# A change to a kernel

A Trainium2 kernel in raw Bass. Each change is traced through the code before it is run; then its result is given, and at the end why.

## The inputs

From the reference program:

~~~python
D_MODEL = 1024
BATCH = 1
SEQ = 1024
DEPTH = 1
CHUNK = 64
Q_BLOCK = 128
DIFF_HEADS = 4
DIFF_DH = 64
DIFF_QK_W = DIFF_HEADS * 2 * DIFF_DH
DIFF_V_W = DIFF_HEADS * 2 * DIFF_DH
GLA_HEADS = 4
GLA_DK = 64
GLA_DV = 128
GLA_QK_W = GLA_HEADS * GLA_DK
GLA_V_W = GLA_HEADS * GLA_DV
GLA_RANK = 16
GLA_GATE_NORM = 16.0
IN_WIDTHS = (DIFF_QK_W, DIFF_QK_W, DIFF_V_W,
             GLA_QK_W, GLA_QK_W, GLA_V_W, GLA_V_W, GLA_RANK,
             D_MODEL, D_MODEL)
IN_WIDTH = sum(IN_WIDTHS)
N_EXPERTS = 32
TOP_K = 4
D_FF = D_MODEL
SWIGLU_LIMIT = 7.0
SWIGLU_ALPHA = 1.702
MOE_BLOCK = 128
N_MOD = 6
EPS = 1e-6
kernel_name = 'hybrid_diffattn_gla_moe_block'
_drawn_inputs = setup_inputs
def setup_inputs(seed: int = 0) -> dict:
    key = jax.random.key(seed)
    ks = jax.random.split(key, 26)
    f32 = jnp.float32
    L, D, E, F = DEPTH, D_MODEL, N_EXPERTS, D_FF
    def nrm(k, shape, scale):
        return jax.random.normal(k, shape, f32) * scale
    return {
        'x': nrm(ks[0], (BATCH, SEQ, D), 1.0),
        'c': nrm(ks[1], (BATCH, D), 1.0),
        'w_ada': nrm(ks[2], (L, D, N_MOD * D), D ** -0.5),
        'b_ada': nrm(ks[3], (L, N_MOD * D), 0.02),
        'norm1_g': 1.0 + nrm(ks[4], (L, D), 0.1),
        'w_in': nrm(ks[5], (L, D, IN_WIDTH), D ** -0.5),
        'lambda_q1': nrm(ks[6], (L, DIFF_DH), 0.1),
        'lambda_k1': nrm(ks[7], (L, DIFF_DH), 0.1),
        'lambda_q2': nrm(ks[8], (L, DIFF_DH), 0.1),
        'lambda_k2': nrm(ks[9], (L, DIFF_DH), 0.1),
        'diff_norm_g': 1.0 + nrm(ks[10], (L, 2 * DIFF_DH), 0.1),
        'w_alpha_up': nrm(ks[11], (L, GLA_RANK, GLA_QK_W), GLA_RANK ** -0.5),
        'b_alpha': nrm(ks[12], (L, GLA_QK_W), 0.1),
        'gla_norm_g': 1.0 + nrm(ks[13], (L, GLA_DV), 0.1),
        'w_branch_diff': nrm(ks[14], (L, DIFF_V_W, D), DIFF_V_W ** -0.5),
        'w_branch_gla': nrm(ks[15], (L, GLA_V_W, D), GLA_V_W ** -0.5),
        'w_out': nrm(ks[16], (L, D, D), D ** -0.5),
        'norm2_g': 1.0 + nrm(ks[17], (L, D), 0.1),
        'w_router': nrm(ks[18], (L, D, E), D ** -0.5),
        'b_router': nrm(ks[19], (L, E), 0.01),
        'w_gate_up': nrm(ks[20], (L, E, D, 2 * F), D ** -0.5),
        'b_gate_up': nrm(ks[21], (L, E, 2 * F), 0.01),
        'w_down': nrm(ks[22], (L, E, F, D), F ** -0.5),
        'b_down': nrm(ks[23], (L, E, D), 0.01),
        'final_norm_g': 1.0 + nrm(ks[24], (D,), 0.1),
    }
def setup_inputs(seed=0):
    import zlib
    import numpy as np
    out = dict(_drawn_inputs(seed))
    spreads = {}
    factors = {'lambda_q1': 125.968,
     'lambda_k2': 142.472,
     'b_gate_up': 8.0,
     'b_down': 8.0,
     'lambda_k1': 5.047}
    for name, (base, spread) in spreads.items():
        noise = np.random.default_rng([zlib.crc32(name.encode()), seed]).standard_normal(out[name].shape)
        drawn = base * np.exp(spread * noise) if base else spread * noise
        out[name] = jnp.asarray(drawn.astype(out[name].dtype))
    for name, factor in factors.items():
        out[name] = (out[name] * factor).astype(out[name].dtype)
    return out
~~~

## The kernel

This version passes the check below. Parts that the changes do not touch are left out, as marked.

~~~python
import math
from contextlib import ExitStack
import concourse.bass as bass
from concourse import mybir
F32 = mybir.dt.float32
F32R = mybir.dt.float32r
I32 = mybir.dt.int32
U32 = mybir.dt.uint32
ALU = mybir.AluOpType
ACT = mybir.ActivationFunctionType
AX = mybir.AxisListType.X
P = 128
D = 1024
SEQ = 1024
KT = D // P
NT = SEQ // P
CHUNK = 64
HEADS = 4
DH = 64
DV = 128
RANK = 16
# ... lines 22 to 29 left out
N = 512
# ... lines 31 to 34 left out
LIST = SEQ
# ... lines 36 to 47 left out
    def __init__(self, eng, sem, base=0):
        self.eng, self.sem, self.base, self.n = eng, sem, base, 0
# ... lines 50 to 59 left out
def next_offset(nc):
    return -(-nc.sbuf_base // 32) * 32
# ... lines 62 to 65 left out
def phase_modulate(nc, m):
    sem, sb = m.sem, m.scoped
# ... lines 68 to 73 left out
    with ExitStack() as ctx:
# ... lines 75 to 78 left out
        part = sb(ctx, "part0", [P, 2, 2, N], F32)
# ... lines 80 to 141 left out
        def _(act):
# ... lines 143 to 159 left out
            for k in range(KT):
                act.wait_ge(turned, k + 1)
                act.activation(vt[:, k], pt[:, k % TURNED], ACT.Copy).then_inc(kept, 1)
            def high(k):
# ... lines 164 to 167 left out
                act.activation(m.hTH[:, k], vt[:, k], ACT.Copy).then_inc(hi_done, 1)
# ... lines 169 to 179 left out
        def _(pool):
# ... lines 181 to 188 left out
            pool.dma_start(m.lrT[RANK:RANK + 1, :], ones_row[:]).then_inc(ones_out, 16)
            pool.wait_ge(ones_out, 16)
        @block.vector
        def _(dve):
# ... lines 193 to 229 left out
            def low(k):
                dve.wait_ge(hi_done, k + 1)
                dve.tensor_tensor(m.hTL[:, k], vt[:, k], m.hTH[:, k].bitcast(F32), ALU.subtract).then_inc(lo_done, 1)
# ... lines 233 to 250 left out
        def _(pe):
# ... lines 252 to 259 left out
            def add_sums(h):
                pe.wait_ge(part_done, counts((h + 1) * KT)[1])
                for v in range(2):
                    for j in range(HALF):
                        ins = pe.matmul(pv[:, h, v * HALF + j:v * HALF + j + 1], part[:, h, v, j * P:(j + 1) * P], one[:], start=False, stop=(h == 1),
# ... lines 265 to 289 left out
def load_w_in(m, eng, q, done):
    w = m.w_in[0].rearrange("(k p) n -> p k n", p=P)
    eng.dma_start(m.win_raw[:, q % 2], w[:, :, W_IN_COLUMNS[q]:W_IN_COLUMNS[q] + N]).then_inc(done, 16)
UNITS = 8
CHUNKS = 6
SWISH = 3
def phase_project(nc, m):
    sem, sb = m.sem, m.scoped
    with ExitStack() as ctx:
        raw = m.win_raw
        wH = sb(ctx, "win_hi", [P, 2, KT, N], F32R)
        wL = sb(ctx, "win_lo", [P, 2, KT, N], F32R)
        outb = sb(ctx, "out_stage", [P, 4, N], F32)
        wada = sb(ctx, "wada_later", [P, 2, D], F32)
        part = sb(ctx, "part", [P, 2, D], F32)
        ones = sb(ctx, "ones_mod", [P, P], F32)
# ... lines 306 to 311 stand in the diff
        unit = sem("p_unit")
        evac = sem("p_evac")
# ... lines 314 to 328 left out
        def by_token(q):
            return q < 4
        @block.gpsimd
        def _(pool):
            for q in range(1, CHUNKS):
# ... lines 334 to 339 stand in the diff
                j, k = i // KT, i % KT
                sp.dma_start(wada[:, i % 2], m.w_ada[0, k * P:(k + 1) * P, (2 + j) * D:(3 + j) * D]).then_inc(wada_in[i % 2], 16)
# ... lines 342 to 345 left out
            for q in range(CHUNKS):
                for x in range(UNITS):
                    u = q * UNITS + x
# ... lines 349 to 355 left out
                    if by_token(q):
                        to = m.by_token[q, x * P:(x + 1) * P, :]
# ... lines 358 to 360 left out
            for i in range(4):
                sp.wait_ge(stored[i], 16 * 2 * CHUNKS)
        @block.scalar
        def _(act):
            def piece(q, k):
                if k == 0 and q:
                    act.wait_ge(raw_in[q % 2], 16 * ((q + 1) // 2))
                act.activation(wH[:, q % 2, k], raw[:, q % 2, k], ACT.Copy).then_inc(hi, 1)
            for k in range(KT):
                piece(0, k)
            for q in range(CHUNKS):
                for x in range(UNITS):
                    if q + 1 < CHUNKS:
                        if x == 0 and q:
                            act.wait_ge(unit, q * UNITS)
                        piece(q + 1, x)
                    act.wait_ge(unit, q * UNITS + x + 1)
# ... lines 378 to 380 left out
                        act.activation(outb[:, x % 4], ps[:, x % 4], ACT.Sigmoid).then_inc(sigm, 1)
                    else:
# ... lines 383 to 388 stand in the diff
                dve.wait_ge(hi, q * KT + k + 1)
                dve.tensor_tensor(wL[:, q % 2, k], raw[:, q % 2, k], wH[:, q % 2, k].bitcast(F32), ALU.subtract).then_inc(lo, 1)
            def vector_part(i):
                j, k = i // KT, i % KT
                dve.wait_ge(wada_in[i % 2], 16 * (i // 2 + 1))
                if k == 0:
                    ins = dve.tensor_scalar(part[:, j % 2], wada[:, i % 2], m.csil[:, k:k + 1], None, ALU.mult)
                else:
                    dve.wait_ge(part_done, i)
                    ins = dve.scalar_tensor_tensor(out=part[:, j % 2], in0=wada[:, i % 2], scalar=m.csil[:, k:k + 1], in1=part[:, j % 2], op0=ALU.mult, op1=ALU.add)
# ... lines 399 to 405 left out
            for q in range(CHUNKS):
                for x in range(UNITS):
                    u = q * UNITS + x
                    if q + 1 < CHUNKS:
# ... lines 410 to 414 left out
                            dve.wait_ge(bada_in, 32)
                        add_bias(u // KT - 1)
# ... lines 417 to 422 stand in the diff
        @block.tensor
        def _(pe):
            def broadcast(j):
# ... lines 426 to 428 left out
                for half in range(2):
                    ins = pe.matmul(pm[:, half], ones[:], part[:, j % 2, half * N:(half + 1) * N], start=True, stop=True)
                ins.then_inc(bcast_done, 1)
            pe.wait_ge(ones_set, 1)
            for q in range(CHUNKS):
                b = q % 2
                for x in range(UNITS):
                    u = q * UNITS + x
# ... lines 437 to 440 left out
                    for k in range(KT):
                        if x == 0:
                            pe.wait_ge(lo, q * KT + k + 1)
                        if by_token(q):
                            a = (m.hTH[:, k, x * P:(x + 1) * P], m.hTL[:, k, x * P:(x + 1) * P])
                            w = (wH[:, b, k], wL[:, b, k])
                        else:
                            mt, half = x // 2, x % 2
                            a = (wH[:, b, k, mt * P:(mt + 1) * P], wL[:, b, k, mt * P:(mt + 1) * P])
                            w = (m.hTH[:, k, half * N:(half + 1) * N], m.hTL[:, k, half * N:(half + 1) * N])
                        ins = three(pe, ps[:, x % 4], a, w, k == 0, k == KT - 1)
                    ins.then_inc(unit, 1)
def phase_attention(nc, m):
    sem, sb = m.sem, m.scoped
    G = 4
    with ExitStack() as ctx:
        raw = sb(ctx, "wg_raw", [P, KT, P], F32)
        wH = sb(ctx, "wg_hi", [P, 2, KT, P], F32R)
        wL = sb(ctx, "wg_lo", [P, 2, KT, P], F32R)
        qT = sb(ctx, "a_qT", [P, 2, SEQ], F32)
        kT = sb(ctx, "a_kT", [P, 2, SEQ], F32)
        vh = sb(ctx, "a_v", [P, 2, NT, DV], F32)
        bias = sb(ctx, "a_bias", [P, 2, SEQ], F32)
        lam = sb(ctx, "a_lam", [P, 8], F32)
# ... lines 465 to 469 left out
        at = sb(ctx, "a_at", [P, SEQ], F32)
# ... lines 471 to 474 left out
        rank_raw = sb(ctx, "wr_raw", [P, KT, RANK], F32)
        rank_hi = sb(ctx, "wr_hi", [P, KT, RANK], F32R)
        rank_lo = sb(ctx, "wr_lo", [P, KT, RANK], F32R)
# ... lines 478 to 483 left out
        on = at[:].rearrange("p (b j n) -> p b j n", b=2, j=G)
# ... lines 485 to 489 left out
        head_in = [sem(f"a_head_in{i}") for i in range(2)]
# ... lines 491 to 507 left out
        rstd = sem("a_rstd")
        normed = sem("a_normed")
# ... lines 510 to 515 stand in the diff
        gate_lo = sem("a_gate_lo")
        rank_hi_done = sem("a_rank_hi")
        rank_lo_done = sem("a_rank_lo")
        gate_done = sem("a_gate_done")
        gate_out = sem("a_gate_out")
        gate_stored = sem("a_gate_stored")
        block = ctx.enter_context(nc.Block())
        U = 2 * NT
        PAIRS = HEADS // 2
        GROUPS = 4 * N // P
# ... lines 526 to 540 stand in the diff
        @block.sync
        def _(sp):
# ... lines 543 to 550 stand in the diff
                    sp.wait_ge(pv, U * i + (b + 1) * NT)
# ... lines 552 to 560 stand in the diff
            w = m.w_in[0].rearrange("(k p) n -> p k n", p=P)
            def load(g):
# ... lines 563 to 585 stand in the diff
                        pool.dma_start(m.lrT[0:RANK, i0 * N:(i0 + 1) * N], outb[0:RANK]).then_inc(gate_stored, 16)
            pool.wait_ge(gate_stored, 16 * PAIRS * PAIR_TILES)
        def of(b, i):
            return b * NT + i
        @block.tensor
        def _(pe):
            def score_of(i0, b, i):
# ... lines 593 to 599 stand in the diff
                    for c in range(0, L, N):
                        w = min(N, L - c)
                        ins = pe.matmul(pS[:, p, c:c + w], qT[r, b, i * P:(i + 1) * P], kT[r, b, c:c + w], start=True, stop=True)
                    ins.then_inc(score, 1)
            def turn_of(i0, b, i):
# ... lines 605 to 607 left out
                for c in range(i + 1):
                    ins = pe.transpose(pT[:, c * P:(c + 1) * P], at[:, c * P:(c + 1) * P], m.ident[:])
                ins.then_inc(turned, 1)
            def value_of(i0, b, i):
                u = of(b, i) + U * i0
                pe.wait_ge(aT_done, u + 2)
# ... lines 614 to 619 stand in the diff
            def gate_part(i0, k_, part):
                x = tile_at(i0, k_)
                u = gate_of(i0, k_)
                g, half = u // 2, u % 2
                if part == 0:
                    pe.wait_ge(gate_lo, g + 1)
                    pe.wait_ge(gate_out, x)
                for k in range(part * KT // 2, (part + 1) * KT // 2):
                    cols = slice(half * N, (half + 1) * N)
                    ins = three(pe, pG[:], (wH[:, g % 2, k], wL[:, g % 2, k]), (m.hTH[:, k, cols], m.hTL[:, k, cols]), k == 0, k == KT - 1)
                if part:
# ... lines 631 to 637 stand in the diff
                ins.then_inc(gate_done, 1)
            def turn_out(i0, g):
                pe.wait_ge(normed, U // G * i0 + g + 1)
                pe.wait_ge(lo, U // G * i0 + g + 1)
# ... lines 642 to 644 left out
            pe.sem_inc(biased, 2)
            pe.sem_inc(kept_done, 1)
# ... lines 647 to 674 stand in the diff
        def _(dve):
            v = Count(dve, vec)
# ... lines 677 to 688 left out
            def lambda_ready():
                v = Count(dve, lam_ready)
                dve.wait_ge(lame_done, 1)
# ... lines 692 to 697 stand in the diff
                                  wH[:, g % 2].bitcast(F32).rearrange("p k n -> p (k n)"), ALU.subtract).then_inc(gate_lo, 1)
            def rank_low():
                dve.wait_ge(rank_hi_done, 1)
                dve.tensor_tensor(rank_lo[:], rank_raw[:], rank_hi[:].bitcast(F32), ALU.subtract).then_inc(rank_lo_done, 1)
            start = v.n
            def body(i0):
# ... lines 704 to 715 left out
                def mix_of(b, i):
# ... lines 717 to 723 left out
                    v.step(dve.tensor_scalar(at[:, 0:L], pr[:, s, 0, 0:L], ri[:, s, 0:1], None, ALU.mult))
                    dve.scalar_tensor_tensor(out=at[:, 0:L], in0=pr[:, s, 1, 0:L], scalar=ri[:, s, 1:2], in1=at[:, 0:L],
# ... lines 726 to 730 left out
                def norm_of(g):
                    dve.wait_ge(rstd, i0 + 1)
                    dve.wait_ge(turned_o, U // G * i0 + g + 1)
                    units = slice(g * G, (g + 1) * G)
                    dve.tensor_tensor(on[:, g % 2], kept[:, units], nrm[:, 2, units].unsqueeze(2).to_broadcast([P, G, DV]), ALU.mult).then_inc(normed, 1)
                def low_of(g):
                    dve.wait_ge(hi, U // G * i0 + g + 1)
                    per = NT // G
                    at_ = (slice(None), 2 * i0 + g // per, slice(g % per * G * P, (g % per + 1) * G * P))
                    dve.scalar_tensor_tensor(out=m.aTL[at_], in0=pQ[:].rearrange("p j n -> p (j n)"), scalar=m.cols[:, 0:1],
                                             in1=m.aTH[at_].bitcast(F32), op0=ALU.mult, op1=ALU.subtract).then_inc(lo, 1)
                seq = [(b, i) for b in range(2) for i in range(NT)]
                def low_behind(k):
                    u = gate_of(i0, k)
                    if u % 2 and u // 2 + 1 < GROUPS:
                        gate_low(u // 2 + 1)
                for n in range(U + 1):
# ... lines 748 to 751 left out
                    if n >= 2:
                        keep(*seq[n - 2])
# ... lines 754 to 773 stand in the diff
            head_pairs(dve, body)
# ... lines 775 to 795 stand in the diff
            def body(i0):
                def exp_of(b, i):
# ... lines 798 to 804 left out
                def copy_of(b, i):
# ... lines 806 to 808 left out
                    act.activation(aT[:, 0:(i + 1) * P], pT[:, 0:(i + 1) * P], ACT.Copy).then_inc(aT_done, 1)
# ... lines 810 to 814 left out
                def high_of(g):
                    act.wait_ge(turned_o, U // G * i0 + g + 3)
                    per = NT // G
# ... lines 818 to 823 stand in the diff
                    if n < U:
                        exp_of(*seq[n])
                    if i0 == 0 and n == 0:
                        act.wait_ge(lam_done, 4)
# ... lines 828 to 837 stand in the diff
                square_of(*seq[U - 1])
                act.wait_ge(sumsq, U * i0 + U + 1)
# ... lines 840 to 851 stand in the diff
def phase_gla(nc, m):
    sem, sb = m.sem, m.scoped
    HALF = NT // 2
    with ExitStack() as ctx:
# ... lines 856 to 858 left out
        lr = sb(ctx, "g_lr", [RANK + 1, SEQ], F32)
        wup = sb(ctx, "g_wup", [RANK + 1, 256], F32)
# ... lines 861 to 894 left out
        v_in = [sem(f"g_v_in{i}") for i in range(2)]
# ... lines 896 to 920 left out
        lo = sem("g_lo")
# ... lines 922 to 934 left out
        def _(sp):
            sp.dma_start(lr[:], m.lrT[:, :]).then_inc(once_in, 16)
            sp.dma_start(bd[:], m.b_down[0]).then_inc(bd_in, 16)
            def load(t, b):
                sp.dma_start(qk[:, b].rearrange("p a n -> p (a n)"), m.by_token[1, t * P:(t + 1) * P, :]).then_inc(tile_in[b], 16)
            def load_v(t, b):
                rows = slice(t * P, (t + 1) * P)
                sp.dma_start(gv[:, b].rearrange("p h n -> p (h n)"), m.by_token[2, rows, :]).then_inc(v_in[b], 16)
                sp.dma_start(gr[:, b], m.by_token[3, rows, :]).then_inc(v_in[b], 16)
# ... lines 944 to 981 left out
        def _(pe):
# ... lines 983 to 1006 left out
            def within(t, b):
                pe.wait_ge(v_in[b], 16 * (t - b) + 32)
# ... lines 1009 to 1012 left out
            def between(t, b, j):
                rows = slice(j * CHUNK, (j + 1) * CHUNK)
# ... lines 1015 to 1022 left out
            def turn_out(t):
                pe.wait_ge(normed, t + 1)
                if t >= 2:
                    pe.wait_ge(lo, t - 1)
# ... lines 1027 to 1053 left out
        def _(act):
# ... lines 1055 to 1072 left out
            def copy_turned(a, b):
                act.wait_ge(turned, a + 1)
                act.activation(qsT[:, b], pT[:], ACT.Copy).then_inc(qsT_done, 1)
# ... lines 1076 to 1079 left out
            def high(t):
                act.wait_ge(turned_o, t + 1)
                act.activation(m.gTH[:, :, t * P:(t + 1) * P], pQ[t % 2][:].rearrange("p a n -> p (a n)").rearrange("p (h n) -> p h n", h=HEADS),
                               ACT.Copy, scale=m.cols[:, 1:2]).then_inc(hi, 1)
# ... lines 1084 to 1090 left out
            act.dma_start(wup[0:RANK], m.w_alpha_up[0]).then_inc(wup_in, 16)
            act.dma_start(wup[RANK:RANK + 1], m.b_alpha).then_inc(wup_in, 16)
            act.sem_inc(summed, 2)
            act.wait_ge(bd_gated, 1)
            for j in range(2):
                act.activation(bd3[j * NE:(j + 1) * NE], bd[:], ACT.Copy).then_inc(bd_hi, 1)
# ... lines 1097 to 1104 left out
        def _(dve):
# ... lines 1106 to 1112 left out
            dve.tensor_tensor(bd3[2 * NE:3 * NE], bd[:], bd3[0:NE].bitcast(F32), ALU.subtract).then_inc(bd_lo, 1)
            def log_alpha(j):
                ts = FIRST[j]
                dve.wait_ge(soft_done, j + 1)
                dve.scalar_tensor_tensor(out=la[:, ts], in0=z_of(ts), scalar=0.0, in1=za[:, ts], op0=ALU.min, op1=ALU.subtract).then_inc(la_done, 1)
# ... lines 1118 to 1136 left out
            def gate(t, b):
                dve.wait_ge(squared, t + 1)
                dve.wait_ge(v_in[b], 16 * (t - b) + 32)
# ... lines 1140 to 1147 left out
            def low(t):
                dve.wait_ge(hi, t + 1)
                cols = slice(t * P, (t + 1) * P)
                dve.scalar_tensor_tensor(out=m.gTL[:, :, cols],
                                         in0=pQ[t % 2][:].rearrange("p a n -> p (a n)").rearrange("p (h n) -> p h n", h=HEADS), scalar=m.cols[:, 1:2],
                                         in1=m.gTH[:, :, cols].bitcast(F32), op0=ALU.mult, op1=ALU.subtract).then_inc(lo, 1)
# ... lines 1154 to 1177 left out
def phase_merge(nc, m):
    sem, sb = m.sem, m.scoped
    with ExitStack() as ctx:
        raw = m.wb_raw
        wH = sb(ctx, "wb_hi", [P, 2, 2 * HEADS, P], F32R)
        wL = sb(ctx, "wb_lo", [P, 2, 2 * HEADS, P], F32R)
        gate = sb(ctx, "gate_in", [P, 2, 2, SEQ], F32)
# ... lines 1185 to 1188 left out
        gate_in = [sem(f"b_gate_in{i}") for i in range(2)]
# ... lines 1190 to 1195 left out
        lo = sem("b_lo")
# ... lines 1197 to 1213 left out
        def _(sp):
            sp.sem_inc(wlo, 2)
            sp.sem_inc(lo, 4)
            for b in range(2):
                sp.sem_inc(raw_in[b], 32)
            def gates(q, b):
                sp.wait_ge(lo, 2 * q + 2)
                for j in range(2):
                    sp.dma_start(gate[:, b, j], m.gatesT.rearrange("(j a) r n -> j (a r) n", j=2)[j, bass.ds(q * P, P), :]).then_inc(gate_in[b], 16)
# ... lines 1223 to 1234 left out
        def _(act):
            act.sem_inc(unit, 4)
            def weights(q, b):
                act.wait_ge(raw_in[b], 16 * (q - b) + 32)
                act.wait_ge(unit, 2 * q + 2)
                act.activation(wH[:, b].rearrange("p k n -> p (k n)"), raw[:, b].rearrange("p j k n -> p (j k n)"), ACT.Copy).then_inc(whi, 1)
            def rest(q, b):
                act.wait_ge(gate_in[b], 16 * (q - b) + 32)
                act.activation(gate[:, b], gate[:, b], ACT.Sigmoid).then_inc(gate_on, 1)
                for half in range(2):
                    u = 2 * q + half
                    act.wait_ge(summed, u + 1)
                    act.activation(m.mTH[:, bass.ds(q, 1), half * N:(half + 1) * N].rearrange("p a n -> p (a n)"), mg[:, half], ACT.Copy).then_inc(hi, 1)
            tiles_ahead(act, weights, rest)
        @block.vector
        def _(dve):
            def weights(q, b):
                dve.wait_ge(whi, q + 1)
                dve.tensor_tensor(wL[:, b].rearrange("p k n -> p (k n)"), raw[:, b].rearrange("p j k n -> p (j k n)"),
                                  wH[:, b].bitcast(F32).rearrange("p k n -> p (k n)"), ALU.subtract).then_inc(wlo, 1)
            def rest(q, b):
                dve.wait_ge(gate_on, q + 1)
                for half in range(2):
# ... lines 1258 to 1266 left out
                    dve.tensor_tensor(m.mTL[to].rearrange("p a n -> p (a n)"), mg[:, half], m.mTH[to].bitcast(F32).rearrange("p a n -> p (a n)"), ALU.subtract).then_inc(lo, 1)
# ... lines 1268 to 1283 left out
def routing_tiles(m, ctx, name, rank_ps=None):
    r, sb, sem = Memory(), m.scoped, m.sem
# ... lines 1286 to 1293 left out
    r.at = sb(ctx, name + "_at", [P, TOPK, NE], F32)
# ... lines 1295 to 1313 left out
def select_experts(dve, v, m, r, t, n):
# ... lines 1315 to 1318 left out
    dve.tensor_scalar(r.sh[:, b], r.top[:, b, 0:TOPK], r.top[:, b, 0:1], None, ALU.subtract).then_inc(r.shifted, 1)
# ... lines 1320 to 1367 left out
def keep_weights(dve, v, m, r, t, n):
# ... lines 1369 to 1372 left out
    dve.tensor_tensor(low, r.ps[0:NE, 1], high.bitcast(F32), ALU.subtract).then_inc(r.wc_kept, 1)
# ... lines 1374 to 1394 left out
OUT_AHEAD = 2
RANK_K, TURN_H_K, LOGIT_K = 1, 4, 7
def phase_out(nc, m):
    sem, sb = m.sem, m.scoped
    with ExitStack() as ctx:
        more = sb(ctx, "wo_raw", [P, 4 - OUT_AHEAD, D], F32)
        raw = [m.wo_ahead[:, k] if k < OUT_AHEAD else more[:, k - OUT_AHEAD] for k in range(4)]
        wH = sb(ctx, "wo_hi", [P, KT, D], F32R)
        wL = sb(ctx, "wo_lo", [P, KT, D], F32R)
# ... lines 1404 to 1446 left out
        def _(sp):
            for k in range(KT):
# ... lines 1449 to 1453 left out
                sp.dma_start(raw[k % 4], m.w_out[0, k * P:(k + 1) * P, :]).then_inc(raw_in[k % 4], 16)
# ... lines 1455 to 1458 left out
            for t in range(NT):
                rows = slice(t * P, (t + 1) * P)
                if t == 0:
                    sp.wait_ge(zeroed, 1)
                sp.dma_start(m.y_sum[rows, :].rearrange("p (a n) -> p a n", a=4), zeros).then_inc(zero_out, 16)
# ... lines 1464 to 1466 left out
                sp.dma_start(m.x2[rows, :], x2[:, t % 2]).then_inc(stored[t % 2], 16)
# ... lines 1468 to 1470 left out
                sp.dma_start(m.h2[rows, :], h2[:, t % 2]).then_inc(stored[t % 2], 16)
# ... lines 1472 to 1475 left out
        def _(act):
            for k in range(KT):
                act.wait_ge(raw_in[k % 4], 16 * (k // 4 + 1))
                act.activation(wH[:, k], raw[k % 4], ACT.Copy).then_inc(whi, 1)
            def turned_out(t):
# ... lines 1481 to 1483 left out
                act.activation(h2T[:], pT[:], ACT.Copy).then_inc(h2T_done, 1)
# ... lines 1485 to 1519 left out
        def _(dve):
            v = Count(dve, r.vec)
            for k in range(KT):
                dve.wait_ge(whi, k + 1)
                dve.tensor_tensor(wL[:, k], raw[k % 4], wH[:, k].bitcast(F32), ALU.subtract).then_inc(wlo, 1)
# ... lines 1525 to 1561 left out
        def _(pe):
            def product(t):
                if t >= 2:
                    pe.wait_ge(resid, t - 1)
                rows = slice(t * P, (t + 1) * P)
# ... lines 1567 to 1609 left out
def phase_route(nc, m):
    sem, sb = m.sem, m.scoped
    ROWS = MAX_ROUNDS + 2
    PIECES = KT // 2
    with ExitStack() as ctx:
# ... lines 1615 to 1701 left out
        def _(dve):
# ... lines 1703 to 1742 left out
            at = rid[0:1, :]
# ... lines 1744 to 1788 left out
def gu_high(act, m, b, j):
    act.activation(m.gu_hi[:, b, 2 * j:2 * j + 2], m.gu_raw[:, b, 2 * j:2 * j + 2].rearrange("p k g n -> p k (g n)"), ACT.Copy).then_inc(m.gu_hi_done, 1)
def gu_low(dve, m, b, j):
    dve.tensor_tensor(m.gu_lo[:, b, 2 * j:2 * j + 2], m.gu_raw[:, b, 2 * j:2 * j + 2].rearrange("p k g n -> p k (g n)"),
                      m.gu_hi[:, b, 2 * j:2 * j + 2].bitcast(F32), ALU.subtract).then_inc(m.gu_lo_done, 1)
# ... lines 1794 to 1796 left out
def phase_experts(nc, m):
    sem, sb = m.sem, m.scoped
    KD = FC // P
    QG = 4
    with ExitStack() as ctx:
# ... lines 1802 to 1805 left out
        xg, rows = m.xg, m.rows
# ... lines 1807 to 1965 left out
        def _(pool):
            def fetch(r):
                at = entry(pool, r, 1, NE * LIST - P)
# ... lines 1969 to 1975 left out
            def add_rows(s, part, done):
                pool.indirect_dma_start(out=m.y_sum[:, :], out_offset=bass.IndirectOffsetOnAxis(ap=dest[0:part.stop - part.start, 0, s, 0:1].bitcast(U32), axis=0),
                                        in_=ys[part, s], in_offset=None, compute_op=ALU.add).then_inc(done, 16)
# ... lines 1979 to 1995 left out
            pool.tensor_copy(dest[:, 1], rows[:, :, 1:3]).then_inc(dest_kept, 1)
# ... lines 1997 to 2003 left out
            def body(r, U, two, first):
# ... lines 2005 to 2012 left out
                pool.tensor_copy(dest[:, 1], rows[:, :, 1:3]).then_inc(dest_kept, 1)
# ... lines 2014 to 2132 left out
        def _(act):
# ... lines 2134 to 2138 left out
            def dn_piece(r, c, j):
# ... lines 2140 to 2142 left out
                act.activation(dn_hi[:, b, j], dn_raw[:, b, j], ACT.Copy).then_inc(dn_hi_done, 1)
            def stage_x(r, i):
                count = 4 * r + i
                act.wait_ge(x_turned, count + 1)
                act.activation(xT[:, 1 - i // 2, 4 * (i % 2):4 * (i % 2) + 4].rearrange("p k n -> p (k n)"), p_xt[:], ACT.Copy).then_inc(xT_done, 1)
            def spill(n, parity):
                act.wait_ge(hidden, n + 3)
                act.wait_ge(with_bias, n + 1)
                act.activation(low[:], p_gu[BOTTOM, parity], ACT.Copy).then_inc(low_out, 1)
# ... lines 2152 to 2162 left out
            def high_x_of(half):
                k = slice(half * (KT // 2), (half + 1) * (KT // 2))
                act.activation(x_hi[:, k], xT[:, 0, k], ACT.Copy).then_inc(x_hi_done, 1)
# ... lines 2166 to 2168 left out
            def high_x1(r, turned=None):
                act.wait_ge(xT_done, turned or 4 * r + 3)
                act.activation(x_both[:, :, TOP], xT[:, 1, :, TOP], ACT.Copy).then_inc(x1_hi_done, 1)
            def high_a(n, s=0):
                act.wait_ge(a_turned, n + 1)
                act.wait_ge(dn_done, n + 2)
                if s:
                    at_ = p_at[:, 0:FC].rearrange("p (k n) -> p k n", n=P)
                    act.activation(a_hi[:, :, TOP], at_[:, :, TOP], ACT.Copy).then_inc(a_hi_done, 1)
                else:
                    act.activation(a_hi[:].rearrange("p k n -> p (k n)"), p_at[:, 0:FC], ACT.Copy).then_inc(a_hi_done, 1)
            def evacuate(n, s, done, count, kept):
# ... lines 2181 to 2184 left out
                act.activation(ys[:, s], p_dn[:, s], ACT.Copy, scale=dest[:, 0, s, 1:2].bitcast(F32)).then_inc(y_out, 1)
# ... lines 2186 to 2188 left out
            for s in range(SLOTS):
                for half in range(2):
                    act.wait_ge(x_turned, 2 * s + half + 1)
                    act.activation(xT[:, s, 4 * half:4 * half + 4].rearrange("p k n -> p (k n)"), p_dn[:, s, half * N:(half + 1) * N], ACT.Copy).then_inc(xT_done, 1)
# ... lines 2193 to 2287 left out
        def _(dve):
# ... lines 2289 to 2292 left out
            def dn_piece(count, c, j):
                b = c % 2
                dve.wait_ge(dn_hi_done, count + 1)
                dve.tensor_tensor(dn_lo[:, b, j], dn_raw[:, b, j], dn_hi[:, b, j].bitcast(F32), ALU.subtract).then_inc(dn_lo_done, 1)
# ... lines 2297 to 2318 left out
            def low_x1(r):
                dve.wait_ge(x1_hi_done, r + 1)
                dve.tensor_tensor(x_both[:, :, BOTTOM], xT[:, 1, :, BOTTOM], x_both[:, :, TOP].bitcast(F32), ALU.subtract).then_inc(x1_lo_done, 1)
            def low_x(r, half):
                k = slice(half * (KT // 2), (half + 1) * (KT // 2))
                dve.wait_ge(x_hi_done, 2 * r + half + 1)
                dve.tensor_tensor(x_lo[:, k], xT[:, 0, k], x_hi[:, k].bitcast(F32), ALU.subtract).then_inc(x_lo_done, 1)
            def low_a(n, s=0):
                dve.wait_ge(a_hi_done, n + 1)
                if s:
                    at_ = p_at[:, 0:FC].rearrange("p (k n) -> p k n", n=P)
                    dve.tensor_tensor(a_hi[:, :, BOTTOM], at_[:, :, TOP], a_hi[:, :, TOP].bitcast(F32), ALU.subtract).then_inc(a_lo_done, 1)
                    return
                dve.tensor_tensor(a_lo[:].rearrange("p k n -> p (k n)"), p_at[:, 0:FC], a_hi[:].rearrange("p k n -> p (k n)").bitcast(F32),
                                  ALU.subtract).then_inc(a_lo_done, 1)
# ... lines 2334 to 2401 left out
    k, sem = Memory(), m.sem
# ... lines 2403 to 2406 left out
        return nc.alloc_sbuf_tensor_at(name, shape, dt, offset=at)
# ... lines 2408 to 2421 left out
    k.to = m.scoped(ctx, "c_to", [P, 1], F32)
# ... lines 2423 to 2489 left out
def combine_scalar(act, m, k):
    act.wait_ge(k.bd_in, 16)
    act.activation(k.bd3, k.bd, ACT.Copy).then_inc(k.bd_done, 1)
    for half in range(2):
        cols = slice(half * N, (half + 1) * N)
        act.wait_ge(k.last_gated, half + 1)
        act.activation(k.y_hi[:, cols], k.last[:, cols], ACT.Copy).then_inc(k.last_hi, 1)
# ... lines 2497 to 2501 left out
def combine_vector(dve, m, k, dest):
# ... lines 2503 to 2510 left out
    def last_low(half):
        cols = slice(half * N, (half + 1) * N)
        dve.wait_ge(k.last_hi, half + 1)
        dve.tensor_tensor(k.y_lo[:, cols], k.last[:, cols], k.y_hi[:, cols].bitcast(F32), ALU.subtract).then_inc(k.last_lo, 1)
# ... lines 2515 to 2544 left out
def build(nc, x, c, w_ada, b_ada, norm1_g, w_in, lambda_q1, lambda_k1, lambda_q2, lambda_k2, diff_norm_g, w_alpha_up, b_alpha,
          gla_norm_g, w_branch_diff, w_branch_gla, w_out, norm2_g, w_router, b_router, w_gate_up, b_gate_up, w_down, b_down,
          final_norm_g, out):
    with ExitStack() as ctx:
        m = Memory()
        m.x, m.c_, m.w_ada, m.b_ada, m.norm1_g, m.w_in = x, c, w_ada, b_ada, norm1_g, w_in
# ... lines 2551 to 2557 left out
        m.by_token = dram("proj_by_token", [4, SEQ, N])
        m.qkT = dram("qk_transposed", [2, N, SEQ])
        m.gatesT = dram("gates_transposed", [4, N, SEQ])
        m.lrT = dram("low_rank_transposed", [RANK + 1, SEQ])
# ... lines 2562 to 2569 left out
        def sem(name):
            phase_sems.append(nc.alloc_semaphore(name))
            return phase_sems[-1]
# ... lines 2573 to 2576 left out
        m.sem = sem
        m.scoped = lambda c, name, shape, dt: c.enter_context(nc.sbuf_tensor(name, shape, dt))
        m.psum = lambda c, name, shape: c.enter_context(nc.psum_tensor(name, shape, F32))
        sb = lambda name, shape, dt: m.scoped(ctx, name, shape, dt)
# ... lines 2581 to 2590 left out
        with ExitStack() as merged:
            with ExitStack() as scope:
                with ExitStack() as normed:
# ... lines 2594 to 2599 stand in the diff
                        phase_project(nc, m)
                        end_phase()
# ... lines 2602 to 2609 left out
                m.wb_raw = ahead.enter_context(nc.sbuf_tensor("wb_raw", [P, 2, 2, HEADS, P], F32, side="right"))
# ... lines 2611 to 2632 left out
        with ExitStack() as raw:
            m.raw_at = next_offset(nc)
            m.gu_raw = m.scoped(raw, "gu_raw", [P, 2, KT, 2, FC], F32)
            m.dn_raw = m.scoped(raw, "dn_raw", [P, 2, FC // P, D], F32)
            m.gu_bias_at = next_offset(nc)
            m.gu_bias = m.scoped(raw, "gu_bias", [P, 2, 2, FC], F32)
            m.bias_hl = m.scoped(raw, "bias_hi_lo", [P, FF], F32R)
            m.pick_of = m.scoped(raw, "round_expert", [P, 64], F32)
# ... lines 2641 to 2681 left out
~~~

## The check

Each version is built for the chip and then run in the instruction-level simulator with its race detector on. The run must end, and the outputs must be finite and agree with the reference within bounds. A version can fail by a data race, a semaphore race, a deadlock, NaN or inf, wrong values, a read of memory that it has not written, or a refusal by the build. The simulator fills memory that was never written with NaN and refuses most reads of bytes that still belong to an earlier tile. The race detector takes semaphore waits and drains, with what follows from them, as order. Queue order serves between TensorE's matmuls and transposes, except in the row-tile case below; on another engine it does not order a compute instruction's write after an earlier compute instruction's read, whatever the distance. It also counts as data races, when nothing orders them, two engines on one PSUM bank and 32-partition quadrant, reads included; two matmuls from different row tiles of one tiling mode into one bank and quadrant; and two Pool instructions in which different Q7 cores both read or both write the same 16 partitions, the cores being counted from each operand's start partition. A wait on an engine's compute instruction covers its earlier compute instructions. Most reads of SBUF or PSUM bytes last written under another tensor's name are refused, padding included.

## Change 1, to the kernel above

~~~diff
--- before.py
+++ after.py
@@ -306,6 +306,11 @@
         ps = m.psum(ctx, "ps1", [P, 4, N])
         pm = m.psum(ctx, "pm", [P, 2, N])
         g2 = wada[:, 0]
+        gate_raw = nc.alloc_sbuf_tensor_at("first_gate_raw", [P, KT, P], F32, offset=m.win_at)
+        gate_hi = nc.alloc_sbuf_tensor_at("first_gate_hi", [P, KT, P], F32R, offset=m.win_at + KT * P * 4)
+        gate_lo = nc.alloc_sbuf_tensor_at("first_gate_lo", [P, KT, P], F32R, offset=m.win_at + 3 * KT * P * 4)
+        gate_in = sem("p_gate_in")
+        gate_hi_done = sem("p_gate_hi")
         raw_in = [sem(f"p_raw_in{i}") for i in range(2)]
         hi = sem("p_hi")
         lo = sem("p_lo")
@@ -334,6 +339,9 @@
                 if q >= 2:
                     pool.wait_ge(lo, (q - 1) * KT)
                 load_w_in(m, pool, q, raw_in[q % 2])
+            pool.wait_ge(lo, (CHUNKS - 1) * KT)
+            col = 6 * N + RANK
+            pool.dma_start(gate_raw[:], m.w_in[0].rearrange("(k p) n -> p k n", p=P)[:, :, col:col + P]).then_inc(gate_in, 16)
         @block.sync
         def _(sp):
             def load_part(i):
@@ -383,6 +391,9 @@
                         if q == SWISH + 1 and x == 0:
                             act.wait_ge(evac, q * UNITS)
                         act.activation(outb[:, x % 4], ps[:, x % 4], ACT.Copy).then_inc(evac, 1)
+                    if (q, x) == (CHUNKS - 1, UNITS // 2):
+                        act.wait_ge(gate_in, 16)
+                        act.activation(gate_hi[:], gate_raw[:], ACT.Copy).then_inc(gate_hi_done, 1)
         @block.vector
         def _(dve):
             def piece(q, k):
@@ -417,6 +428,8 @@
                     if q == SWISH:
                         dve.wait_ge(sigm, x + 1)
                         dve.tensor_tensor(outb[:, x % 4], ps[:, x % 4], outb[:, x % 4], ALU.mult).then_inc(evac, 1)
+            dve.wait_ge(gate_hi_done, 1)
+            dve.tensor_tensor(gate_lo[:], gate_raw[:], gate_hi[:].bitcast(F32), ALU.subtract)
             dve.wait_ge(g2_in, 16)
             dve.wait_ge(mod_done, BLOCKS)
             dve.scalar_tensor_tensor(out=vector_of(2), in0=vector_of(2), scalar=1.0, in1=g2, op0=ALU.add, op1=ALU.mult)
@@ -510,6 +523,7 @@
         turned_o = sem("a_turned_o")
         hi = sem("a_hi")
         lo = sem("a_lo")
+        v_in = [sem(f"a_v_in{i}") for i in range(2)]
         gate_in = sem("a_gate_in")
         rank_in = sem("a_rank_in")
         gate_hi = sem("a_gate_hi")
@@ -526,15 +540,18 @@
         PAIR_TILES = U + 1
         BARE = (6, 10, 14)
         FILLED = [n for n in range(U) if n not in BARE]
-        LOW_RANK = len(FILLED)
-        TAIL = [LOW_RANK + 1 + j for j in range(len(BARE))]
+        AHEAD = (1, 0)
+        LOW_RANK = [len(FILLED) + a for a in AHEAD]
+        TAIL = [list(range(LOW_RANK[i0] + 1, PAIR_TILES)) for i0 in range(PAIRS)]
+        def fill_of(i0, n):
+            return AHEAD[i0] + FILLED.index(n)
         def tile_at(i0, k):
             return PAIR_TILES * i0 + k
         def gate_of(i0, k):
-            return U * i0 + (k if k < LOW_RANK else k - 1)
+            return U * i0 + (k if k < LOW_RANK[i0] else k - 1)
         def place_of(u):
-            k = u % U
-            return tile_at(u // U, k if k < LOW_RANK else k + 1)
+            i0, k = u // U, u % U
+            return tile_at(i0, k if k < LOW_RANK[i0] else k + 1)
         def head_pairs(eng, body):
             for i in range(PAIRS):
                 body(i)
@@ -543,8 +560,6 @@
             def lambdas():
                 for j, w in enumerate((m.lambda_q1, m.lambda_k1, m.lambda_q2, m.lambda_k2)):
                     sp.dma_start(lam4[:, j], w.to_broadcast([P, DH])).then_inc(once_in, 16)
-                sp.wait_ge(gate_in, 16)
-                sp.wait_ge(rank_in, 16)
             sp.sem_inc(pv, U)
             def body(i):
                 for b in range(2):
@@ -552,9 +567,12 @@
                     rows = slice((2 * i + b) * P, (2 * i + b + 1) * P)
                     sp.dma_start(qT[:, b], m.qkT[0, rows, :]).then_inc(head_in[b], 16)
                     sp.dma_start(kT[:, b], m.qkT[1, rows, :]).then_inc(head_in[b], 16)
-                    sp.dma_start(vh[:, b], m.by_token[0].rearrange("(t p) n -> p t n", p=P)[:, :, rows]).then_inc(head_in[b], 16)
                     if i == 0 and b == 0:
                         lambdas()
+                    sp.dma_start(vh[:, b], m.by_token[0].rearrange("(t p) n -> p t n", p=P)[:, :, rows]).then_inc(v_in[b], 16)
+                    if i == 0 and b == 0:
+                        sp.wait_ge(gate_in, 16)
+                        sp.wait_ge(rank_in, 16)
             head_pairs(sp, body)
         @block.gpsimd
         def _(pool):
@@ -563,23 +581,21 @@
                 col = 6 * N + RANK + g * P
                 pool.dma_start(raw[:], w[:, :, col:col + P]).then_inc(gate_in, 16)
             pool.iota(disti, [[1, SEQ]], base=-(SEQ - P), channel_multiplier=-1).then_inc(dist_done, 1)
-            load(0)
+            load(1)
             pool.dma_start(rank_raw[:], w[:, :, 6 * N:6 * N + RANK]).then_inc(rank_in, 16)
             pool.wait_ge(bias_done, 2)
             tail = bias[0:CHUNK, :, SEQ - CHUNK:SEQ]
             pool.memset(tail, MASKED).then_inc(bias_done, 1)
-            pool.wait_ge(gate_lo, 1)
-            load(1)
             for i0 in range(PAIRS):
                 for k in range(PAIR_TILES):
                     x = tile_at(i0, k)
                     u = gate_of(i0, k)
                     g = u // 2
-                    if k != LOW_RANK and u % 2 == 0 and 2 <= g + 1 < GROUPS:
+                    if k != LOW_RANK[i0] and u % 2 == 0 and 2 <= g + 1 < GROUPS:
                         pool.wait_ge(gate_lo, g + 1)
                         load(g + 1)
                     pool.wait_ge(gate_out, x + 1)
-                    if k != LOW_RANK:
+                    if k != LOW_RANK[i0]:
                         to = m.gatesT.rearrange("a r n -> (a r) n")[g * P:(g + 1) * P, u % 2 * N:(u % 2 + 1) * N]
                         pool.dma_start(to, outb[:]).then_inc(gate_stored, 16)
                     else:
@@ -593,7 +609,7 @@
                 u = of(b, i) + U * i0
                 L = (i + 1) * P
                 if i == 0:
-                    pe.wait_ge(head_in[b], 48 * (i0 + 1))
+                    pe.wait_ge(head_in[b], 32 * (i0 + 1))
                 pe.wait_ge(biased, 2 * u + 2)
                 for p in range(2):
                     r = slice(p * DH, (p + 1) * DH)
@@ -614,6 +630,8 @@
                 pe.wait_ge(kept_done, u + 1)
                 if b == 0 and i == 0:
                     pe.wait_ge(lo, U // G * i0 + 1)
+                if i == 0:
+                    pe.wait_ge(v_in[b], 16 * (i0 + 1))
                 for c in range(i + 1):
                     ins = pe.matmul(pO[:, 0], aT[:, c * P:(c + 1) * P], vh[:, b, c], start=(c == 0), stop=(c == i))
                 ins.then_inc(pv, 1)
@@ -631,7 +649,7 @@
                     ins.then_inc(gate_done, 1)
             def low_rank(i0):
                 pe.wait_ge(rank_lo_done, 1)
-                pe.wait_ge(gate_out, tile_at(i0, LOW_RANK))
+                pe.wait_ge(gate_out, tile_at(i0, LOW_RANK[i0]))
                 cols = slice(i0 * N, (i0 + 1) * N)
                 for k in range(KT):
                     ins = three(pe, pG[0:RANK], (rank_hi[:, k], rank_lo[:, k]), (m.hTH[:, k, cols], m.hTL[:, k, cols]), k == 0, k == KT - 1)
@@ -647,28 +665,34 @@
             pe.sem_inc(lo, 1)
             def body(i0):
                 seq = [(b, i) for b in range(2) for i in range(NT)]
+                for k in range(AHEAD[i0]):
+                    for part in range(2):
+                        gate_part(i0, k, part)
                 for n in range(U + 1):
                     if n < U:
                         score_of(i0, *seq[n])
                     if n in FILLED:
-                        gate_part(i0, FILLED.index(n), 0)
+                        gate_part(i0, fill_of(i0, n), 0)
                     if n >= 1:
                         turn_of(i0, *seq[n - 1])
                     if n in FILLED:
-                        gate_part(i0, FILLED.index(n), 1)
+                        gate_part(i0, fill_of(i0, n), 1)
                     if n == U:
                         low_rank(i0)
                     if n >= 1:
                         value_of(i0, *seq[n - 1])
+                tail = TAIL[i0]
                 for part in range(2):
-                    gate_part(i0, TAIL[0], part)
+                    gate_part(i0, tail[0], part)
                 turn_out(i0, 0)
-                gate_part(i0, TAIL[1], 0)
+                gate_part(i0, tail[1], 0)
                 turn_out(i0, 1)
-                gate_part(i0, TAIL[1], 1)
-                gate_part(i0, TAIL[2], 0)
+                gate_part(i0, tail[1], 1)
+                if len(tail) > 2:
+                    gate_part(i0, tail[2], 0)
                 turn_out(i0, 2)
-                gate_part(i0, TAIL[2], 1)
+                if len(tail) > 2:
+                    gate_part(i0, tail[2], 1)
                 turn_out(i0, 3)
             head_pairs(pe, body)
         @block.vector
@@ -692,6 +716,7 @@
                 v.step(dve.tensor_tensor(lam[:, 4:5], lam[:, 3:4], lam[:, 2:3], ALU.subtract))
                 v.step(dve.tensor_scalar(lam[:, 5:6], lam[:, 4:5], -LAMBDA_INIT, None, ALU.add))
             dve.wait_ge(bias_done, 3)
+            dve.sem_inc(gate_lo, 1)
             def gate_low(g):
                 dve.wait_ge(gate_hi, g + 1)
                 dve.tensor_tensor(wL[:, g % 2].rearrange("p k n -> p (k n)"), raw[:].rearrange("p k n -> p (k n)"),
@@ -754,20 +779,19 @@
                     if n < U:
                         bias_of(*seq[n])
                     if i0 == 0 and n == 0:
-                        gate_low(0)
                         lambdas()
                     if i0 == 0 and n == 2:
                         rank_low()
                     if n in FILLED:
-                        low_behind(FILLED.index(n))
+                        low_behind(fill_of(i0, n))
                 keep(*seq[U - 1])
                 for g in range(U // G + 1):
                     if g < U // G:
                         norm_of(g)
                     if g >= 1:
                         low_of(g - 1)
-                    if g < len(TAIL):
-                        low_behind(TAIL[g])
+                    if g < len(TAIL[i0]):
+                        low_behind(TAIL[i0][g])
                 v.step(dve.tensor_scalar(bias[:], bias[:], 2.0 ** (-16.0 / HEADS), None, ALU.mult))
                 assert v.n == PER, v.n
             PER = 3 * U + 1
@@ -775,21 +799,25 @@
         @block.scalar
         def _(act):
             def gate_high(g):
-                act.wait_ge(gate_in, 16 * (g + 1))
+                act.wait_ge(gate_in, 16 * g)
                 if g >= 2:
                     act.wait_ge(gate_done, place_of(2 * g - 3) + 1)
                 act.activation(wH[:, g % 2].rearrange("p k n -> p (k n)"), raw[:].rearrange("p k n -> p (k n)"), ACT.Copy).then_inc(gate_hi, 1)
-            def gate_evacuate(i0, k):
+            def gate_out_of(i0, k):
                 x = tile_at(i0, k)
                 act.wait_ge(gate_done, x + 1)
                 if x:
                     act.wait_ge(gate_stored, 16 * x)
-                r = slice(0, RANK if k == LOW_RANK else P)
+                r = slice(0, RANK if k == LOW_RANK[i0] else P)
                 act.activation(outb[r], pG[r], ACT.Copy).then_inc(gate_out, 1)
+            def next_high(i0, k):
                 u = gate_of(i0, k)
-                if k != LOW_RANK and u % 2 == 0 and u // 2 + 1 < GROUPS:
+                if k != LOW_RANK[i0] and u % 2 == 0 and u // 2 + 1 < GROUPS:
                     gate_high(u // 2 + 1)
-            gate_high(0)
+            def gate_evacuate(i0, k):
+                gate_out_of(i0, k)
+                next_high(i0, k)
+            act.sem_inc(gate_hi, 1)
             act.sem_inc(aT_done, 1)
             act.sem_inc(turned, 1)
             act.sem_inc(turned_o, 2)
@@ -818,6 +846,8 @@
                     to = m.aTH[:, 2 * i0 + g // per, g % per * G * P:(g % per + 1) * G * P]
                     act.activation(to, pQ[:].rearrange("p j n -> p (j n)"), ACT.Copy, scale=m.cols[:, 0:1]).then_inc(hi, 1)
                 seq = [(b, i) for b in range(2) for i in range(NT)]
+                for k in range(AHEAD[i0]):
+                    gate_out_of(i0, k)
                 for n in range(U + 1):
                     if n >= 1:
                         copy_of(*seq[n - 1])
@@ -828,10 +858,13 @@
                         act.activation(lam[:, 2:4], lam[:, 0:2], ACT.Exp).then_inc(lame_done, 1)
                     if n >= 2:
                         square_of(*seq[n - 2])
+                    if n == 0:
+                        for k in range(AHEAD[i0]):
+                            next_high(i0, k)
                     if n in FILLED:
-                        gate_evacuate(i0, FILLED.index(n))
+                        gate_evacuate(i0, fill_of(i0, n))
                     if n == U:
-                        gate_evacuate(i0, LOW_RANK)
+                        gate_evacuate(i0, LOW_RANK[i0])
                     if i0 == 0 and n == 1:
                         act.wait_ge(rank_in, 16)
                         act.activation(rank_hi[:], rank_raw[:], ACT.Copy).then_inc(rank_hi_done, 1)
@@ -840,12 +873,14 @@
                 act.activation(nrm[:, 1], nrm[:, 0], ACT.Ln, scale=1.0 / DV, bias=m.eps[:, 0:1]).then_inc(logd, 1)
                 act.wait_ge(logd, i0 + 1)
                 act.activation(nrm[:, 2], nrm[:, 1], ACT.Exp, scale=-0.5).then_inc(rstd, 1)
-                gate_evacuate(i0, TAIL[0])
+                tail = TAIL[i0]
+                gate_evacuate(i0, tail[0])
                 high_of(0)
                 high_of(1)
-                gate_evacuate(i0, TAIL[1])
+                gate_evacuate(i0, tail[1])
                 high_of(2)
-                gate_evacuate(i0, TAIL[2])
+                if len(tail) > 2:
+                    gate_evacuate(i0, tail[2])
                 high_of(3)
             act.sem_inc(sumsq, 1)
             head_pairs(act, body)
@@ -2594,6 +2629,7 @@
                     m.hTH = m.scoped(normed, "hT_hi", [P, KT, SEQ], F32R)
                     m.hTL = m.scoped(normed, "hT_lo", [P, KT, SEQ], F32R)
                     with ExitStack() as first:
+                        m.win_at = next_offset(nc)
                         m.win_raw = m.scoped(first, "win_raw", [P, 2, KT, N], F32)
                         phase_modulate(nc, m)
                         end_phase()
~~~

### Trace

1. Hunks, in order.
- phase_project: three tensors at fixed offsets, `first_gate_raw` at win_at, `first_gate_hi` at +KT*P*4, `first_gate_lo` at +3*KT*P*4; semaphores p_gate_in and p_gate_hi.
- Pool: a wait on `lo`, then a DMA of gate columns col..col+128 into gate_raw.
- Scalar: at (q, x) = (5, 4), a wait on gate_in and a copy to gate_hi. Vector: after the loop, a subtract into gate_lo with no increment.
- phase_attention: v_in pair; AHEAD, LOW_RANK, TAIL and fill_of renumber the gate tiles.
- Sync: vh moves onto v_in, and the gate_in/rank_in waits come after it. Pool: load(0) and its gate_lo wait go; load(1) comes first.
- PE: head_in 48 becomes 32, v_in wait in value_of, one gate tile ahead for i0 = 0, shorter tail.
- Vector: `dve.sem_inc(gate_lo, 1)` replaces gate_low(0). Scalar: `act.sem_inc(gate_hi, 1)` replaces gate_high(0); gate_high waits 16*g; the evacuation is split.
- build: `m.win_at = next_offset(nc)` just before win_raw.

2. Placement in phase_project. KT*P*4 = 8*128*4 = 4096 bytes. gate_raw covers 0..4096 from win_at, gate_hi 4096..8192, gate_lo 12288..16384. win_raw is [P,2,KT,N] fp32, so slot 0 is 8*512*4 = 16384 bytes. All three lie in slot 0 and inside win_raw. No space is added.

3. Does the new DMA overwrite raw slot 0 too early? Slot 0 holds chunks 0, 2 and 4. The pool waits for `lo` >= (6-1)*8 = 40, which needs the vector pieces of chunks 0..4. Each follows `hi`, hence the scalar's read of the same piece. Chunk 5 sits in slot 1. The DMA is ordered after every slot 0 reader.

4. Do the writes of gate_hi and gate_lo also come after those readers? The scalar waits `gate_in` 16, which follows the pool's wait on lo 40. The vector waits `gate_hi_done` 1, which follows the scalar copy. Both inherit the order. The operands are SBUF with 1024 elements per partition, and every new read in this phase is of a tensor written under the same name. Closed.

5. Can (5, 4) hang? lo 40 is reached while q = 3, because pieces of q+1 are made there. The scalar's chunk 5 pieces are made during q = 4. The DMA needs nothing from later in the scalar stream. No cycle. The subtract has no increment; the phase boundary is `end_phase()`, whose body is left out, and phase ends in the passing kernel already separate engine writes from the next phase.

6. Columns: `col = 6 * N + RANK` equals load(g) at g = 0, so the values would be right for group 0.

7. Gate numbering. U = 16, FILLED has 13 entries, PAIR_TILES = 17. LOW_RANK = [14, 13], TAIL = [[15, 16], [14, 15, 16]]. For i0 = 0: tile 0 ahead, tiles 1..13 filled, 14 low rank, 15 and 16 tail, which makes 16 gate tiles. For i0 = 1: 0..12, low rank 13, then 14..16, again 16. gate_of(0, 15) = 14, gate_of(1, 0) = 16. place_of(13) = 13, place_of(14) = 15. Consistent.

8. Group flow, first trips. The pool loads group 1 at once; gate_high(1) waits 16*1. It runs from next_high(0, 0), after the scalar evacuated tile 0 in gate_out_of. gate_high brings gate_hi to 2; gate_low(1), from low_behind(1) at n = 0 (u = 1), waits 2 and brings gate_lo to 2. The PE needs gate_lo 2 for tile 2. The pool's load(2) at u = 2 waits gate_lo 2, so the raw buffer is free. Matches.

9. A middle trip: tail tile 15 of i0 = 0 has u = 14. The pool waits gate_lo 8, given by gate_low(7) at u = 13, and loads group 8. The scalar's gate_high(8) waits gate_in 128, and gate_done place_of(13)+1 = 14. gate_low(8) comes at u = 15. The last trip, u = 30, gives group 16, and `u // 2 + 1 < GROUPS` is false, so nothing is loaded. No deadlock shows.

10. Startup cycle? The scalar waits gate_done 1 before its first exp. The PE's tile 0 needs gate_lo 1, from the vector's sem_inc after bias_done 3; the pool adds the last of those increments after bias_done 2. The bias producers are in lines left out; the vector waited there before its first unit in the passing version too.

11. The q/k/v split. head_in[b] gets two DMAs per pair, waits 32 and 64. v_in[b] gets one, waits 16 and 32. The next pair's loads follow `sp.wait_ge(pv, U * i + (b + 1) * NT)`, so a second round cannot fill a first-round count. The wait in value_of at i = 0 precedes the first vh read of each b. Closed.

12. Who now writes attention's group 0 weights? gate_part(0, 0, 0) reads `wH[:, g % 2, k]` and `wL[:, g % 2, k]` with g = 0. These are the tensors `sb(ctx, "wg_hi", [P, 2, KT, P], F32R)` and `"wg_lo"`, declared unchanged. gate_high(0) and gate_low(0) are gone, and the two sem_incs only raise counts. The first writes under those names are gate_high(1) and gate_low(1), both to slot 1. Slot 0 is first written for group 2.

13. Do the addresses coincide? If wg_raw starts at win_at, wg_hi starts at +4096 and wg_lo at +12288, so the slot 0 halves are exactly first_gate_hi and first_gate_lo. The data would then be physically right. But those bytes were last written under `first_gate_hi` and `first_gate_lo`, and the read is under `wg_hi` and `wg_lo`. The check refuses most reads of bytes last written under another tensor's name. Should the base differ instead, the bytes hold something else or were never written, and the same kind of refusal follows.

14. Is it reached on every schedule? The PE passes gate_lo >= 1 and gate_out >= 0 and issues the first matmul of tile 0 at k = 0, reading wH[:, 0, 0]. No branch avoids it. This is the first gate work of attention; nothing earlier in the changed code was found faulty.

15. Weighing. Semaphore counts, tile numbering and buffer reuse hold together, and no race or hang was found on the printed lines. The handover of the first gate tile between phases under different tensor names is certain and is met at the PE's first gate matmul in attention. The forecast is a refused read there.

Verdict before the run: it reads memory that it has not written, or goes out of bounds (chance of passing: 8 in 100).

### Result

The version read memory that it had not written, or went out of bounds.

~~~text
RuntimeError: Attempt to read data for sbuf tensor wg_hi (id: 43) accessed memory that's potentially conflicting with
  - first_gate_hi_445 (line 310, 
~~~

## Trying a fix

Steps 12 to 14 found this. The refused `wg_hi` (id 43) read is tile 0's weight; the owner, `first_gate_hi_445` of line 310, is the copy made in phase_project; the message stops there. Group 0 must be read through its writing handles, with `first_gate_lo` mended alike.

~~~diff
--- before.py
+++ after.py
@@ -310,4 +310,5 @@
         gate_hi = nc.alloc_sbuf_tensor_at("first_gate_hi", [P, KT, P], F32R, offset=m.win_at + KT * P * 4)
         gate_lo = nc.alloc_sbuf_tensor_at("first_gate_lo", [P, KT, P], F32R, offset=m.win_at + 3 * KT * P * 4)
+        m.first_gate = (gate_hi, gate_lo)
         gate_in = sem("p_gate_in")
         gate_hi_done = sem("p_gate_hi")
@@ -645,5 +646,6 @@
                 for k in range(part * KT // 2, (part + 1) * KT // 2):
                     cols = slice(half * N, (half + 1) * N)
-                    ins = three(pe, pG[:], (wH[:, g % 2, k], wL[:, g % 2, k]), (m.hTH[:, k, cols], m.hTL[:, k, cols]), k == 0, k == KT - 1)
+                    weights = tuple(t[:, k] for t in m.first_gate) if g == 0 else (wH[:, g % 2, k], wL[:, g % 2, k])
+                    ins = three(pe, pG[:], weights, (m.hTH[:, k, cols], m.hTL[:, k, cols]), k == 0, k == KT - 1)
                 if part:
                     ins.then_inc(gate_done, 1)
~~~

Tiles 0 and 1 now read the names that phase_project wrote, while `wg_hi` and `wg_lo` still reserve the space. Slot 0 is rewritten only by `gate_high(2)`, which waits for `gate_done` 2, and `gate_low(2)` behind it. The main risk is the attention base: the left-out lines must put `wg_raw` at `win_at`, else another write destroys group 0. The overlap named in the message makes that likely. No count or space changes; a hidden later fault remains possible. Chance of passing: 84 in 100.

The patched version passed the check.

The run bears out the name fault in the simulator, not on a chip. It mends `first_gate_hi` and `first_gate_lo` together, and the message names only the first. If the bases coincide, as is likely, the program reads the same bytes as before and only the check is quieted; nothing is given up. "Slot 0 is rewritten only by `gate_high(2)`" is too narrow: the even groups 4 to 14 rewrite it as well, after group 2. "must put `wg_raw` at `win_at`": it suffices that no earlier write hits group 0's bytes. The tile 0 reader is inferred.

## Why change 1 failed

The deciding rule is the check's: most reads of SBUF or PSUM bytes last written under another tensor's name are refused, whatever they hold. Before the change, `gate_high(0)` and `gate_low(0)` wrote slot 0 under the names that `gate_part` read. If attention's tensors began at `m.win_at`, as the offsets intend, slot 0 held the right numbers, so likely only the checker objects. A chip was not run.

The trace in hindsight. Steps 12 to 14 decided it, and they hold. Recounted: 16384 bytes per `win_raw` slot, lo 40, `LOW_RANK` [14, 13], gate_in 128 for group 8, all as stated. Step 13 left the base address open; the message settles that the two high tensors overlap, while exact coincidence remains an inference. Step 5 rested on the unseen `end_phase()` and step 10 on left-out bias lines. The patched version changes no counts or tile numbering, and its pass supports steps 7 to 11 in the simulator.

To carry over. When a change fills bytes through one tensor, such as a fixed-offset alias, check that each later read of them goes under the name of the tensor that last wrote them; matching byte offsets and raised semaphores do not satisfy this checker.
